# A change to a kernel

A Trainium2 kernel in raw Bass for eight cores. Each change is traced through the code before it is run; then its result is given, and at the end why.

## The inputs

From the reference program:

~~~python
D_MODEL = 1024
BATCH = 1
SEQ = 512
DEPTH = 1
DEC_BATCH = 1
DEC_SEQ = 32
PAST_LEN = 1024
CHUNK = 64
EPS = 1e-6
H_A = 8
Q_LORA = 384
KV_LORA = 256
NOPE = 64
ROPE = 32
V_A = 64
ROPE_THETA = 10000.0
Q_BLOCK = 128
MLA_SCALE = (NOPE + ROPE) ** -0.5
H_B = 8
DH_B = 64
BAND_PREV = 8
BAND = (BAND_PREV + 1) * CHUNK
WINDOW_B = BAND_PREV * CHUNK
REL_CLIP = 256
BAND_SCALE = DH_B ** -0.5
PEER_HEADS = 8
N_KEYS = 128
N_EXPERTS = N_KEYS * N_KEYS
D_KEY = 256
TOPK = 16
PEER_BLOCK = 128
PLE_DIM = 256
IN_SPLITS = (Q_LORA, KV_LORA, ROPE, H_B * DH_B, H_B * DH_B, H_B * DH_B, D_MODEL, D_MODEL)
IN_COLS = sum(IN_SPLITS)
kernel_name = "hybrid_mla_band_peer_stream_step"
_drawn_inputs = setup_inputs
def setup_inputs(seed: int = 0) -> dict:
    key = jax.random.key(seed)
    ks = iter(jax.random.split(key, 40))
    nrm = lambda shape, s=1.0: jax.random.normal(next(ks), shape, jnp.float32) * s
    gain = lambda shape: 1.0 + nrm(shape, 0.05)
    wb = min(WINDOW_B, PAST_LEN)
    return {
        "x_prompt": nrm((BATCH, SEQ, D_MODEL)),
        "x_sample": nrm((DEC_BATCH, DEC_SEQ, D_MODEL)),
        "cache_latent": nrm((DEPTH, DEC_BATCH, PAST_LEN, KV_LORA)),
        "cache_krope": nrm((DEPTH, DEC_BATCH, PAST_LEN, ROPE)),
        "cache_band_k": nrm((DEPTH, DEC_BATCH, wb, H_B, DH_B)),
        "cache_band_v": nrm((DEPTH, DEC_BATCH, wb, H_B, DH_B)),
        "p_prompt": nrm((DEPTH, BATCH, SEQ, PLE_DIM)),
        "p_sample": nrm((DEPTH, DEC_BATCH, DEC_SEQ, PLE_DIM)),
        "g_mix": gain((DEPTH, D_MODEL)),
        "w_in": nrm((DEPTH, D_MODEL, IN_COLS), D_MODEL ** -0.5),
        "g_q_lora": gain((DEPTH, Q_LORA)),
        "g_kv_lora": gain((DEPTH, KV_LORA)),
        "w_uq": nrm((DEPTH, Q_LORA, H_A * (NOPE + ROPE)), Q_LORA ** -0.5),
        "w_uk": nrm((DEPTH, KV_LORA, H_A, NOPE), KV_LORA ** -0.5),
        "w_uv": nrm((DEPTH, KV_LORA, H_A, V_A), KV_LORA ** -0.5),
        "rel_bias": nrm((DEPTH, H_B, 2 * REL_CLIP + 1), 0.1),
        "w_a_proj": nrm((DEPTH, H_A * V_A, D_MODEL), (H_A * V_A) ** -0.5),
        "w_b_proj": nrm((DEPTH, H_B * DH_B, D_MODEL), (H_B * DH_B) ** -0.5),
        "w_out": nrm((DEPTH, D_MODEL, D_MODEL), D_MODEL ** -0.5),
        "g_ffn": gain((DEPTH, D_MODEL)),
        "w_query": nrm((DEPTH, D_MODEL, PEER_HEADS * D_KEY), D_MODEL ** -0.5),
        "sub_keys": nrm((DEPTH, PEER_HEADS, 2, N_KEYS, D_KEY // 2), (D_KEY // 2) ** -0.5),
        "expert_u": nrm((DEPTH, N_EXPERTS, D_MODEL), D_MODEL ** -0.5),
        "expert_v": nrm((DEPTH, N_EXPERTS, D_MODEL), 0.5),
        "g_ple": gain((DEPTH, D_MODEL)),
        "w_ple_gate": nrm((DEPTH, D_MODEL, D_MODEL), D_MODEL ** -0.5),
        "w_ple_proj": nrm((DEPTH, PLE_DIM, D_MODEL), PLE_DIM ** -0.5),
        "g_final": gain((D_MODEL,)),
    }
def setup_inputs(seed=0):
    import zlib
    import numpy as np
    out = dict(_drawn_inputs(seed))
    spreads = {}
    factors = {'g_q_lora': 4.268, 'rel_bias': 3.13, 'g_ple': 6.317}
    for name, (base, spread) in spreads.items():
        noise = np.random.default_rng([zlib.crc32(name.encode()), seed]).standard_normal(out[name].shape)
        drawn = base * np.exp(spread * noise) if base else spread * noise
        out[name] = __import__('jax').numpy.asarray(drawn.astype(out[name].dtype))
    for name, factor in factors.items():
        out[name] = (out[name] * factor).astype(out[name].dtype)
    return out
~~~

## The kernel

This version passes the check below. Parts that the changes do not touch are left out, as marked.

~~~python
from contextlib import ExitStack
import numpy as np
import concourse.bass as bass
from concourse import mybir
F32 = mybir.dt.float32
F32R = mybir.dt.float32r
U32 = mybir.dt.uint32
ALU = mybir.AluOpType
ACT = mybir.ActivationFunctionType
AXX = mybir.AxisListType.X
AXXY = mybir.AxisListType.XY
CORES = 8
P = 128
D = 1024
KD = D // P
SEQ, SAMP, PAST = 512, 32, 1024
T = SEQ + SAMP
H2 = T // 2
CH = SEQ // CORES
OS = SAMP // CORES
R = CH + OS
OWN = SEQ - CH
QL, KVL, NOPE, ROPE = 384, 256, 64, 32
HEADS, PAIRS = 8, 4
NQ, NC = QL // P, KVL // P
LATW = KVL + 2 * ROPE
LATU = KVL + ROPE
LATQ = LATU // 4
MLA_SCALE = float(NOPE + ROPE) ** -0.5
BAND_SCALE = 0.125
# ... lines 31 to 37 stand in the diff
EPS = 1e-6
TT = 5
KB = PAST // P + 1
# ... lines 41 to 43 left out
SLOTS, SLOT = 5, 4096
C_IDENT, C_ONES, C_IOTA, C_PAIR, C_PAIRS, C_EPS, C_END = 0, 128, 256, 272, 400, 404, 405
G_MIX, G_Q, G_PLE, G_FFN, G_END = 0, 8, 11, 19, 27
PANELS = [("latent", 1), ("bk", 3), ("cq", 2), ("gate0", 4), ("up", 0), ("gate1", 1), ("bq", 2), ("gate2", 4), ("gate3", 1),
          ("bv", 0), ("mla_cache", 2), ("uv_bias", 4), ("band_cache", 3), ("a_proj", 1), ("b_proj", 0), ("out0", 2),
          ("out1", 4), ("query0", 1), ("query1", 3), ("query2", 0), ("query3", 2), ("ple0", 4)]
SLOT_OF = dict(PANELS)
# ... lines 51 to 57 left out
SAMPLE_UNIT = 3
# ... lines 59 to 66 left out
def schedule():
# ... lines 68 to 75 left out
    for u, first, end in ((1, 0, 8), (2, 9, 19), (3, 19, 30), (4, 31, 42)):
        for j in range(ROUTE_PARTS):
            beside[first + j * (end - first) // ROUTE_PARTS].append(("part", u, j))
    first = items.index((SAMPLE_UNIT + 1, 0))
# ... lines 80 to 92 left out
def accumulate(nc, out, pairs):
    n = len(pairs)
    for j, (lhs, rhs) in enumerate(pairs):
        last = nc.tensor.matmul(out, lhs, rhs, start=j == 0, stop=j == n - 1)
    return last
def layer(nc, d):
    with ExitStack() as outer:
        named = {}
        def S(name):
            if name not in named:
                named[name] = outer.enter_context(nc.semaphore(name))
            return named[name]
        def sb(c, name, shape, dtype=F32):
            return c.enter_context(nc.sbuf_tensor(name, shape, dtype))
        ps = outer.enter_context(nc.psum_tensor("banks", [P, 8, 512], F32))
        with ExitStack() as c:
            ring = sb(c, "ring", [P, SLOTS, SLOT])
        ring_low = sb(outer, "ring_low", [P, SLOTS, SLOT], F32R)
        const = sb(outer, "const", [P, C_END])
# ... lines 112 to 114 left out
        small = sb(outer, "small", [P, 72])
        spare = sb(outer, "spare", [1, 8])
        with ExitStack() as c:
# ... lines 118 to 129 left out
            prob = sb(c, "prob", [P, PAIRS, SEQ])
# ... lines 131 to 137 left out
            bandK = sb(c, "bandK", [P, PAIRS, T])
# ... lines 139 to 144 left out
            cTs = sb(c, "cTs", [P, NC, SAMP])
            kr4 = sb(c, "kr4", [P, TT, P])
            krT = sb(c, "krT", [P, SEQ])
            krS = sb(c, "krS", [P, MLAK])
            mask = sb(c, "mask", [P, SEQ])
            block_of = sb(c, "block_of", [P, PAIRS])
            qrP = sb(c, "qrP", [P, 2, CH])
            qrS = sb(c, "qrS", [P, SR])
            qlP = sb(c, "qlP", [P, NC, HEADS, CH])
            qlS = sb(c, "qlS", [P, NC, HEADS, OS])
            qbT = sb(c, "qbT", [P, PAIRS, CH])
# ... lines 156 to 163 stand in the diff
                oL = sb(late, "oL", [P, NC, HEADS, R])
            def in_place(tile, shape, letters):
                flat = tile.rearrange(f"p {letters} -> p ({letters})") if letters else tile
                return flat[:, 0:shape[0] * shape[1]].rearrange("p (c t) -> p c t", c=shape[0])
            mergedT, xgT = in_place(cT[:, :, :], (KD, R), "f k"), in_place(qlP[:, :, :, :], (KD, R), "f h t")
            oAT, oBT = in_place(mask[:, :], (PAIRS, R), ""), in_place(krT[:, :], (PAIRS, R), "")
            h_high = sb(c, "h_high", [P, KD, T], F32R)
            w_high = sb(c, "w_high", [P, KD, 512], F32R)
        with ExitStack() as c:
# ... lines 173 to 189 left out
            total = sb(c, "total", [P, 2])
# ... lines 191 to 215 left out
        def slot_in(name):
            before = [n for n, s in PANELS[1:] if s == SLOT_OF[name]]
            return S(f"slot_in{SLOT_OF[name]}"), 16 * (before.index(name) + 1)
        def panel(name, k, n, first=0):
            return ring[:, SLOT_OF[name], first:first + k * n].rearrange("p (k n) -> p k n", k=k)
        latw = panel("latent", KD, LATU)
        x_in = [panel(name, 2, T, first) for name, first in X_SLOTS]
        uqn, uqr = panel("up", NQ, 512), panel("up", NQ, 512, 1536)
        ukT = panel("up", PAIRS, KVL, 3072)
# ... lines 225 to 231 stand in the diff
        items = [s[1:] for s in steps if s[0] == "pick"]
        sr = slice(CH, R)
# ... lines 234 to 242 left out
        def columns(bank, n, width=R):
# ... lines 244 to 246 left out
        def unit_rows(j):
            return P if j < PAIRS else SR
# ... lines 249 to 252 left out
        with nc.Block("layer") as block:
            @block.sync
            def _(sp):
                def load(tile, name, sem):
                    sp.dma_start(tile, d[name]).then_inc(S(sem), 16)
                def load_panel(name):
                    before = [n for n, s in PANELS if s == SLOT_OF[name]]
# ... lines 260 to 267 stand in the diff
                    sp.dma_start(x_in[i], d["xT"][:, 2 * i:2 * i + 2, :]).then_inc(S(f"x_in{i}"), 16)
                    cut = slice(2 * i, 2 * i + 2)
                    sp.dma_start(latw[:, cut, :], latent_rows[:, cut, 0:LATU]).then_inc(S(f"x_in{i}"), 16)
                load(const[:, :], "consts", "const_in")
# ... lines 272 to 276 left out
                sp.wait_ge(S("squared"), KD)
                sp.wait_ge(S("high_ready"), KD)
                sp.wait_ge(S("tail_ready"), KD)
                sp.wait_ge(S("low_ready"), KD)
                for name in ("up", "gate1", "bq"):
                    load_panel(name)
                load(krS[:, 0:PAST], "cache_krT", "tables_in")
                load(mask[:, :], "mask", "tables_in")
# ... lines 285 to 290 stand in the diff
                sp.wait_ge(S("krope_ready"), 1)
                sp.dma_start(d["o_krope"][0:CH, :], kr4[CH:P, 3, 0:ROPE]).then_inc(S("own_out"), 16)
                sp.dma_start(d["o_krope"][CH:R, :], kr4[0:OS, 4, 0:ROPE]).then_inc(S("own_out"), 16)
                sp.dma_start(d["o_kept"], d["band_kept"]).then_inc(S("results_out"), 16)
                for name in ("mla_cache", "uv_bias", "band_cache", "a_proj"):
                    load_panel(name)
                sp.wait_ge(S("bandK_in"), 2 * PAIRS)
                sp.dma_start(d["o_bk"], bandK[:, :, OWN:OWN + R]).then_inc(S("own_out"), 16)
                sp.wait_ge(S("bandV_in"), TT + 3)
                sp.dma_start(d["o_bv"][0:CH, :], bandV[CH:P, 3, :]).then_inc(S("own_out"), 16)
                sp.dma_start(d["o_bv"][CH:R, :], bandV[0:OS, 4, :]).then_inc(S("own_out"), 16)
# ... lines 302 to 307 left out
                sp.wait_ge(S("prob_turned"), 2 * PAIRS)
                sp.wait_ge(S("own_out"), 16 * 7)
# ... lines 310 to 315 left out
                sp.wait_ge(S("sample_y_ready"), 1)
                sp.dma_start(d["o_y"][sr, :], y_sample[sr, :]).then_inc(S("results_out"), 16)
                sp.wait_ge(S("y_ready"), 1)
                for n in range(2):
                    sp.dma_start(d["o_y"][0:CH, HALF * n:HALF * (n + 1)], y2[CH * n:CH * (n + 1), :]).then_inc(S("results_out"), 16)
                sp.wait_ge(S("results_out"), 64)
            @block.gpsimd
            def _(pool):
                nc.gpsimd.memset(lat[:, 4, :], 0.0).then_inc(S("pool_step"), 1)
                nc.gpsimd.memset(qbS[:, :], 0.0).then_inc(S("pool_step"), 1)
                pool.wait_ge(S("pool_step"), 2)
                nc.gpsimd.memset(block_of[:, :], 0.0).then_inc(S("pool_step"), 1)
                pool.wait_ge(S("pool_step"), 3)
# ... lines 329 to 334 stand in the diff
                    nc.gpsimd.tensor_scalar(h_tail[:, c, :], x_of(c)[:, OWN:T], gain[:, G_MIX + c:G_MIX + c + 1], None, ALU.mult
                                            ).then_inc(S("tail_ready"), 1)
                for n, name in ((2, "bk"), (4, "bv")):
# ... lines 338 to 340 left out
                    nc.gpsimd.tensor_tensor(low(name)[:, W_CUT:KD, :], panel(name, KD, 512)[:, W_CUT:KD, :],
                                            w_high[:, W_CUT:KD, :].bitcast(F32), ALU.subtract).then_inc(S("tail_ready"), 1)
                pool.wait_ge(S("tables_in"), 16 * 3)
                pool.wait_ge(S("bandV_out"), TT)
                nc.gpsimd.tensor_tensor(xgT[:, :, :], xT[:, :, :], gain[:, G_FFN:G_FFN + KD].unsqueeze(2).to_broadcast([P, KD, R]),
                                        ALU.mult).then_inc(S("pool_step"), 1)
                pool.wait_ge(S("hfT_in"), KD)
                pool.wait_ge(S("own_out"), 16 * 7)
                nc.gpsimd.memset(qTS[:, :, :], 0.0).then_inc(S("pool_step"), 1)
                nc.gpsimd.tensor_copy(spread[:, :, :].rearrange("p c (a t) -> p c a t", t=OS),
                                      hfT[:, :, CH:R].unsqueeze(2).to_broadcast([P, KD, SR, OS])).then_inc(S("pool_step"), 1)
# ... lines 352 to 360 left out
            def _(pe):
                def await_panel(name):
                    pe.wait_ge(*slot_in(name))
                def turned(out, tile, n):
                    return nc.tensor.transpose(out, tile, const[0:n, C_IDENT:C_IDENT + n])
# ... lines 366 to 508 left out
                turned(ps[:, 7, NC * SAMP:(NC + 1) * SAMP], kr4[0:SAMP, 4, :], SAMP).then_inc(S("c_turned"), 1)
# ... lines 510 to 521 left out
                for j in range(PAIRS):
                    two = slice(2 * j, 2 * j + 2)
                    for f in range(NC):
                        nc.tensor.matmul(ps[:, MLA_BANK[j], :], qlP[:, f, two, :].rearrange("p h t -> p (h t)"), cT[:, f, :],
                                         start=f == 0, stop=False)
                for j in range(PAIRS):
# ... lines 528 to 535 stand in the diff
                    last.then_inc(S("prob_turned"), 1)
# ... lines 537 to 555 stand in the diff
                    turn_prob(j, 5 + j % 2)
                pe.wait_ge(S("bandV_in"), TT + 3)
                for j in range(PAIRS):
                    if j == 2:
                        pe.wait_ge(S("mla_exp"), 5)
                    for hh in range(2):
# ... lines 562 to 577 stand in the diff
                    for a in range(4):
                        nc.tensor.matmul(ps[32 * a:32 * a + SR, 6, 0:KVL], probTS[:, 2 * a + k, :], mc[:, 2 * a + k, :],
                                         start=k == 0, stop=k == 1 and a > 0)
                nc.tensor.matmul(ps[0:SR, 6, 0:KVL], probTS[0:SAMP, KB - 1, :], lat[0:SAMP, 4, 0:KVL], start=False, stop=True
                                 ).then_inc(S("sample_mixed"), 1)
                prompt_mix(1)
                pe.wait_ge(S("oS_in"), 1)
                for f in range(NC):
# ... lines 586 to 600 stand in the diff
                    last = accumulate(nc, ps[r, 5, (hd // 2) * R:(hd // 2 + 1) * R],
                                      [(uv[:, f, hd * 64:(hd + 1) * 64], oL[:, f, hd, :]) for f in range(NC)])
                last.then_inc(S("oA_out"), 1)
                for j in range(2, PAIRS):
# ... lines 605 to 615 stand in the diff
                    r = slice(64 * (hd % 2), 64 * (hd % 2) + 64)
                    last = accumulate(nc, ps[r, 7, (hd // 2) * CH:(hd // 2 + 1) * CH],
# ... lines 618 to 623 stand in the diff
                                 ).then_inc(S("sample_mixed"), 1)
                await_panel("a_proj")
# ... lines 626 to 631 stand in the diff
                        for p in range(PAIRS):
                            last = turned(ps[:, 5, p * P:(p + 1) * P], oS[:, p * P:(p + 1) * P], P)
                        last.then_inc(S("oS_turned"), 1)
                await_panel("b_proj")
# ... lines 636 to 643 left out
                await_panel("out0")
                await_panel("out1")
# ... lines 646 to 655 left out
                def rows_in(sample):
                    if not sample:
                        pe.wait_ge(S("x_ready"), 4)
                    for c in range(KD // 2):
                        for n in range(2):
# ... lines 661 to 663 left out
                                out, rows = ps[64 * n:64 * n + 64, 0, c * P:(c + 1) * P], xT[:, 4 * n + c, 0:CH]
                            nc.tensor.matmul(out, rows, const[:, C_IDENT:C_IDENT + P], start=c == 0, stop=False)
# ... lines 666 to 672 stand in the diff
                            last = nc.tensor.matmul(out, spread[:, c, :], ident, start=True, stop=True)
                        else:
# ... lines 675 to 687 left out
                def query_of(j):
                    await_panel(f"query{j}")
# ... lines 690 to 810 left out
            def _(act):
                def copy(out, src, sem, scale=1.0):
                    nc.scalar.activation(out, src, ACT.Copy, scale=scale).then_inc(S(sem), 1)
                count = [0]
                def done(ins):
                    count[0] += 1
                    ins.then_inc(S("scalar_step"), 1)
                def after():
                    act.wait_ge(S("scalar_step"), count[0])
# ... lines 820 to 850 left out
                for t in range(TT):
# ... lines 852 to 855 left out
                    else:
                        for a in range(4):
                            r = slice(32 * a, 32 * a + SAMP)
                            part = nc.scalar.activation(lat[0:SAMP, t, LATQ * a:LATQ * (a + 1)], ps[r, 2 + t, 0:LATQ], ACT.Copy,
                                                        scale=rcol[r, t:t + 1])
# ... lines 861 to 879 left out
                for i in (0, 2):
                    act.wait_ge(S("qlat_out"), i + 1)
                    for tile, cols, sem in ((qlP, slice(0, CH), "qlP_in"), (qlS, slice(CH, R), "qlS_in")):
# ... lines 883 to 892 left out
                act.wait_ge(*slot_in("bv"))
                act.wait_ge(S("bandK_out"), 2 * PAIRS)
                for cut in (slice(0, W_CUT), slice(W_CUT, KD)):
                    nc.scalar.activation(w_high[:, cut, :], panel("bv", KD, 512)[:, cut, :], ACT.Copy).then_inc(S("high_ready"), 1)
# ... lines 897 to 904 left out
                for a in range(4):
                    copy(bandV[0:SAMP, TT - 1, a * P:(a + 1) * P], quarter[32 * a:32 * a + SAMP, :], "bandV_in")
                for j in range(PAIRS):
# ... lines 908 to 929 stand in the diff
                    act.wait_ge(S("o_out"), f + 1)
                    copy(oL[:, f, :, 0:CH], ps[:, 4 + f, :].rearrange("p (h t) -> p h t", h=HEADS), "oL_in")
# ... lines 932 to 934 left out
                copy(probT[:, :, 0:P], ps[:, 2, :].rearrange("p (b r) -> p b r", b=4), "probT_even_in")
                act.wait_ge(S("oA_out"), 1)
# ... lines 937 to 942 stand in the diff
                def sample_step(j):
                    if j in (1, 7):
# ... lines 945 to 948 left out
                        nc.scalar.activation(small[sr, roots:roots + 1], small[sr, sums:sums + 1], ACT.Sqrt,
                                             bias=const[sr, C_EPS:C_EPS + 1], scale=1.0 / D).then_inc(S("sample_rooted"), 1)
                    if j == 5:
                        act.wait_ge(S("sample_inverted"), 4)
                        act.wait_ge(S("sample_gate_out"), 1)
                        for a in range(4):
                            r = slice(32 * a, 32 * a + OS)
                            nc.scalar.activation(gate_sample[sr, 2 * P * a:2 * P * (a + 1)], ps[r, 4, 0:2 * P], ACT.Sigmoid,
                                                 scale=small[r, 45:46]).then_inc(S("sample_gate_in"), 1)
# ... lines 958 to 961 left out
                for step in steps:
                    j = step[1]
                    if step[0] == "query_copy":
# ... lines 965 to 971 stand in the diff
                        n = routed_rows(j)
                        act.wait_ge(S("route_scored"), j + 1)
# ... lines 974 to 1025 left out
            def _(dve):
                tensor_tensor, tensor_scalar, tensor_copy = nc.vector.tensor_tensor, nc.vector.tensor_scalar, nc.vector.tensor_copy
                count = [0]
                def done(ins):
                    count[0] += 1
                    ins.then_inc(S("vector_step"), 1)
                def after():
                    dve.wait_ge(S("vector_step"), count[0])
# ... lines 1034 to 1105 left out
                tensor_tensor(qrP[:, :, :], turned_q[:, 0, :, 0:CH], turned_q[:, 1, :, 0:CH], ALU.add).then_inc(S("qrope_ready"), 1)
                done(tensor_tensor(turned_q[:, 0, :, CH:R], turned_q[:, 0, :, CH:R], turned_q[:, 1, :, CH:R], ALU.add))
                after()
                dve.wait_ge(S("pool_step"), 7)
# ... lines 1110 to 1114 left out
                for i in (1, 3):
                    dve.wait_ge(S("qlat_out"), i + 1)
                    for tile, cols, sem in ((qlP, slice(0, CH), "qlP_in"), (qlS, slice(CH, R), "qlS_in")):
# ... lines 1118 to 1121 left out
                dve.wait_ge(S("pool_step"), 2)
# ... lines 1123 to 1129 left out
                dve.wait_ge(S("tables_in"), 16 * 3)
                tensor_copy(cTs[:, :, :], columns(7, NC, SAMP)).then_inc(S("cTs_in"), 1)
# ... lines 1132 to 1189 stand in the diff
                for f in range(NC):
# ... lines 1191 to 1209 stand in the diff
                dve.wait_ge(S("oS_turned"), 2)
                for hh in range(2):
                    r = slice(64 * hh, 64 * hh + 64)
                    step = P + 2 * OS
                    own_heads = ps[r, 5:7, :].rearrange("p b c -> p (b c)")[:, 0:PAIRS * step].rearrange("p (q x) -> p q x", x=step)
                    nc.vector.tensor_reduce(oBT[r, :, CH:R], own_heads[:, :, OS * hh:OS * hh + P].rearrange(
                        "p q (a x) -> p q x a", x=SR)[:, :, 0:OS, :], AXX, ALU.add).then_inc(S("oBS_in"), 1)
                dve.wait_ge(S("a_out"), 2)
                done(tensor_tensor(gateT[:, 0, 4:KD, :], gateT[:, 0, 4:KD, :], columns(1, 4), ALU.mult))
                for n, (first, end) in enumerate(((0, 4), (4, 6), (6, KD))):
                    rows = slice(first, end)
                    dve.wait_ge(S("b_out"), n + 1)
# ... lines 1222 to 1228 stand in the diff
                        nc.vector.scalar_tensor_tensor(hfT[:, m, :], ps[:, *OUT_AT[m]], gain[:, G_FFN + m:G_FFN + m + 1],
                                                       xgT[:, m, :], ALU.mult, ALU.add).then_inc(S("hfT_in"), 1)
                for n, (first, end) in enumerate(((0, 4), (4, 6), (6, 7), (7, KD))):
# ... lines 1232 to 1408 left out
def kernel(**inputs):
# ... lines 1410 to 1432 left out
    every["mla_cache"] = np.concatenate([tiled(np.ascontiguousarray(lat.T)), tiled(lat)], 1)
# ... lines 1434 to 1451 left out
    const = np.zeros((P, C_END), np.float32)
# ... lines 1453 to 1473 left out
    for core in range(CORES):
# ... lines 1475 to 1485 left out
        turned = np.zeros((TT * P, 2 * ROPE), np.float32)
# ... lines 1487 to 1491 left out
        m["mask"] = np.tile(np.where(later, np.float32(NEG), np.float32(0.0)), (P, 1))
        bias = rel[:, np.clip(own[:, None] - prompt[None], -clip, clip) + clip]
        bias[:, :, later] = NEG
        bias = bias.reshape(PAIRS, 2, CH, SEQ).transpose(1, 2, 0, 3).reshape(P, -1)
        keyS = np.concatenate([PAST - WIN + np.arange(WIN), positions[order[SEQ:]]])
        biasS = np.zeros((P, BANDK), np.float32)
        biasS[:SR] = rel[:, np.clip(positions[ownS][:, None] - keyS[None], -clip, clip) + clip].reshape(SR, BANDK)
        m["uv_bias"] = np.concatenate([tiled(v["w_uv"][0].reshape(KVL, HEADS * 64)), bias, biasS], 1)
# ... lines 1500 to 1521 left out
~~~

## The check

Each version is built for the chip and then run in the instruction-level simulator with its race detector on. The run must end, and the outputs must be finite and agree with the reference within bounds. A version can fail by a data race, a semaphore race, a deadlock, NaN or inf, wrong values, a read of memory that it has not written, or a refusal by the build. The simulator fills memory that was never written with NaN and refuses most reads of bytes that still belong to an earlier tile. The race detector takes semaphore waits and drains, with what follows from them, as order. Queue order serves between TensorE's matmuls and transposes, except in the row-tile case below; on another engine it does not order a compute instruction's write after an earlier compute instruction's read, whatever the distance. It also counts as data races, when nothing orders them, two engines on one PSUM bank and 32-partition quadrant, reads included; two matmuls from different row tiles of one tiling mode into one bank and quadrant; and two Pool instructions in which different Q7 cores both read or both write the same 16 partitions, the cores being counted from each operand's start partition. A wait on an engine's compute instruction covers its earlier compute instructions. Most reads of SBUF or PSUM bytes last written under another tensor's name are refused, padding included.

## Change 1, to the kernel above

~~~diff
--- before.py
+++ after.py
@@ -31,7 +31,7 @@
 WIN = 512
 BANDK = WIN + SAMP
 MLAK = PAST + SAMP
-MLA3 = MLAK // 3
+MLAR, BANDR = PAST // 4, WIN // 4
 SR = HEADS * OS
 NEG = -1e30
 REMOVED = -3e38
@@ -156,8 +156,13 @@
             qbS = sb(c, "qbS", [P, PAIRS * 40])
             h_tail = sb(c, "h_tail", [P, KD, T - OWN])
             gateT = sb(c, "gateT", [P, 2, KD, R])
+            same_row = sb(c, "same_row", [P, P])
+            merge = sb(c, "merge", [P, 2, 8])
+            peaks = sb(c, "peaks", [1, 5, SR])
+            removed = sb(c, "removed", [1, SAMP])
+            biasS = sb(c, "biasS", [P, BANDR + SAMP])
             with ExitStack() as late:
-                probS = sb(late, "probS", [SR, MLAK])
+                probS = sb(late, "probS", [P, MLAR + SAMP])
                 probT = sb(late, "probT", [P, 4, SEQ])
                 probTS = sb(late, "probTS", [P, KB, SR])
                 oS = sb(late, "oS", [P, 512])
@@ -225,7 +230,6 @@
         mcT, mc = panel("mla_cache", NC, PAST), panel("mla_cache", PAST // P, KVL, 2048)
         uv = panel("uv_bias", NC, 512)
         bias = panel("uv_bias", PAIRS, SEQ, 1024)
-        biasS = panel("uv_bias", 1, BANDK, 3072)
         bcK, bcV = panel("band_cache", PAIRS, WIN), panel("band_cache", 4, 512, 2048)
         ple_gate = [panel("ple0", KD, HALF), ple1]
         steps = schedule()
@@ -260,8 +264,8 @@
                     if name != before[0]:
                         for sem, value in USED[before[before.index(name) - 1]]:
                             sp.wait_ge(S(sem), value)
-                    width = d[name].shape[1]
-                    sp.dma_start(ring[:, SLOT_OF[name], 0:width], d[name]).then_inc(slot_in(name)[0], 16)
+                    width = 3072 if name == "uv_bias" else d[name].shape[1]
+                    sp.dma_start(ring[:, SLOT_OF[name], 0:width], d[name][:, 0:width]).then_inc(slot_in(name)[0], 16)
                 load(gain[:, :], "gains", "gain_in")
                 latent_rows = d["latent"].rearrange("p (c n) -> p c n", c=KD)
                 for i in range(4):
@@ -285,6 +289,11 @@
                 sp.dma_start(xT[:, :, :], d["xT"][:, :, OWN:OWN + R]).then_inc(S("tables_in"), 16)
                 for name in ("gate2", "gate3", "bv"):
                     load_panel(name)
+                sp.wait_ge(S("pool_step"), 9)
+                for a in range(4):
+                    first = 3072 + BANDR * a
+                    sp.dma_start(biasS[SR * a:SR * (a + 1), 0:BANDR], d["uv_bias"][0:SR, first:first + BANDR]).then_inc(S("bias_in"), 16)
+                sp.dma_start(biasS[0:SR, BANDR:BANDR + SAMP], d["uv_bias"][0:SR, 3072 + WIN:3072 + BANDK]).then_inc(S("bias_in"), 16)
                 sp.wait_ge(S("latent_ready"), TT)
                 sp.dma_start(d["o_latent"][0:CH, :], lat[CH:P, 3, 0:KVL]).then_inc(S("own_out"), 16)
                 sp.dma_start(d["o_latent"][CH:R, :], lat[0:OS, 4, 0:KVL]).then_inc(S("own_out"), 16)
@@ -329,6 +338,10 @@
                 for j in range(PAIRS):
                     nc.gpsimd.memset(block_of[ROPE * j:ROPE * (j + 1), j:j + 1], 1.0).then_inc(S("pool_step"), 1)
                 pool.wait_ge(S("pool_step"), 7)
+                nc.gpsimd.memset(removed[:, :], NEG).then_inc(S("pool_step"), 1)
+                pool.wait_ge(S("pool_step"), 8)
+                nc.gpsimd.memset(biasS[:, :], 0.0).then_inc(S("pool_step"), 1)
+                pool.wait_ge(S("pool_step"), 9)
                 pool.wait_ge(S("gain_in"), 16)
                 for c in range(KD):
                     pool.wait_ge(S(f"x_in{c // 2}"), 32)
@@ -528,8 +541,40 @@
                     r = slice(ROPE * j, ROPE * (j + 1))
                     nc.tensor.matmul(ps[:, MLA_BANK[j], :], qrP[r, :, :].rearrange("p h t -> p (h t)"), krT[r, :],
                                      start=False, stop=True).then_inc(S("scored"), 1)
+                await_panel("mla_cache")
+                pe.wait_ge(S("tables_in"), 16 * 3)
+                pe.wait_ge(S("gate_in"), 3)
+                for s, (q, keys_of) in enumerate([(qlS[:, f].rearrange("p h t -> p (h t)"), mcT[:, f, :]) for f in range(NC)]
+                                                 + [(qrS[:, :], krS[:, 0:PAST])]):
+                    for a in range(4):
+                        nc.tensor.matmul(ps[32 * a:32 * a + SR, 3, 0:MLAR], q, keys_of[:, MLAR * a:MLAR * (a + 1)],
+                                         start=s == 0, stop=s == NC)
+                accumulate(nc, ps[0:SR, 3, MLAR:MLAR + SAMP], [(qlS[:, f].rearrange("p h t -> p (h t)"), cTs[:, f, :]) for f in range(NC)]
+                           + [(qrS[:, :], krS[:, PAST:MLAK])])
+                def no_new_keys(bank, first):
+                    for a in range(1, 4):
+                        last = nc.tensor.matmul(ps[32 * a:32 * a + SR, bank, first:first + SAMP], const[0:1, C_ONES:C_ONES + SR],
+                                                removed[:, :], start=True, stop=True)
+                    return last
+                no_new_keys(3, MLAR).then_inc(S("scored"), 1)
+                def join_step(n, step, bank):
+                    if step == 0:
+                        pe.wait_ge(S("sample_peaked"), n + 1)
+                        last = nc.tensor.matmul(ps[0:1, bank, 0:P], merge[:, n, 0:1], const[:, C_IDENT:C_IDENT + P], start=True, stop=True)
+                    elif step == 1:
+                        pe.wait_ge(S("peak_joined"), n + 1)
+                        last = nc.tensor.matmul(ps[:, bank, P:P + 1], peaks[:, 1:5, :].rearrange("o a r -> o (a r)"),
+                                                const[0:1, C_ONES:C_ONES + 1], start=True, stop=True)
+                    else:
+                        pe.wait_ge(S("share_ready"), n + 1)
+                        last = nc.tensor.matmul(ps[:, bank, P + 1:P + 2], same_row[:, :], merge[:, n, 5:6], start=True, stop=True)
+                    last.then_inc(S("join_out"), 1)
                 for t in range(TT - 1):
                     band_values(t)
+                    if t == 0:
+                        pe.wait_ge(S("gate_in"), 4)
+                    if t < 3:
+                        join_step(0, t, 4)
                 def turn_prob(j, bank):
                     for b in range(4):
                         last = turned(ps[:, bank, b * P:(b + 1) * P], prob[:, j, b * P:(b + 1) * P], P)
@@ -537,19 +582,13 @@
                 for j in range(2):
                     pe.wait_ge(S("mla_ready"), j + 1)
                     turn_prob(j, 5 + j)
-                await_panel("mla_cache")
-                pe.wait_ge(S("tables_in"), 16 * 3)
-                pe.wait_ge(S("mla_peaked"), 4)
-                pe.wait_ge(S("gate_in"), 4)
-                for j in range(3):
-                    for k0, k1 in ((j * MLA3, min((j + 1) * MLA3, PAST)), (PAST, MLAK)):
-                        if k0 == PAST and j < 2:
-                            continue
-                        keys_of = [mcT[:, f, k0:k1] if k0 < PAST else cTs[:, f, :] for f in range(NC)]
-                        last = accumulate(nc, ps[0:SR, 2 + j, k0 - j * MLA3:k1 - j * MLA3],
-                                          [(qlS[:, f].rearrange("p h t -> p (h t)"), keys_of[f]) for f in range(NC)]
-                                          + [(qrS[:, :], krS[:, k0:k1])])
-                last.then_inc(S("scored"), 1)
+                def turn_sample(bank, blocks, width, count):
+                    pe.wait_ge(S(count), 5)
+                    for b in range(blocks):
+                        turned(ps[:, bank, b * P:(b + 1) * P], probS[:, b * P:(b + 1) * P], P)
+                    turned(ps[0:SAMP, bank, width:width + SR], probS[0:SR, width:width + SAMP], SR).then_inc(S("probS_turned"), 1)
+                pe.wait_ge(S("mla_peaked"), 3)
+                turn_sample(7, 2, MLAR, "mla_exp")
                 for j in range(2, PAIRS):
                     pe.wait_ge(S("mla_ready"), j + 1)
                     pe.wait_ge(S(("probT_even_in", "probT_odd_in")[j % 2]), 1)
@@ -562,16 +601,12 @@
                         r = slice(64 * hh, 64 * hh + 64)
                         last = nc.tensor.matmul(ps[r, j, :], qbT[r, j, :], bandK[r, j, 0:SEQ], start=True, stop=True)
                     last.then_inc(S("band_scored"), 1)
-                pe.wait_ge(S("mla_ready"), 5)
-                for b in range(KB):
-                    n = min(P, MLAK - b * P)
-                    last = turned(ps[0:n, 7, b * SR:(b + 1) * SR], probS[:, b * P:b * P + n], SR)
-                last.then_inc(S("probS_turned"), 1)
                 def prompt_mix(f):
                     accumulate(nc, ps[:, 4 + f, :], [(lat[:, b, f * P:(f + 1) * P], probT[:, b, :]) for b in range(4)]
                                ).then_inc(S("o_out"), 1)
                 pe.wait_ge(S("probT_even_in"), 2)
                 pe.wait_ge(S("probT_odd_in"), 2)
+                pe.wait_ge(S("sample_weighed"), 1)
                 prompt_mix(0)
                 pe.wait_ge(S("probTS_in"), 1)
                 for k in range(2):
@@ -586,15 +621,19 @@
                     last = turned(ps[:, 6, f * P:(f + 1) * P], oS[:, f * P:(f + 1) * P], P)
                 last.then_inc(S("oS_turned"), 1)
                 await_panel("band_cache")
-                accumulate(nc, ps[0:SR, 7, :], [(qbS[:, SR * p:SR * (p + 1)], bcK[:, p, :]) for p in range(PAIRS)])
-                pe.wait_ge(S("oLS_in"), 1)
-                accumulate(nc, ps[0:SR, 6, KVL:KVL + SAMP], [(qbS[:, SR * p:SR * (p + 1)], bandK[:, p, SEQ:T]) for p in range(PAIRS)]
-                           ).then_inc(S("band_scored"), 1)
+                for p in range(PAIRS):
+                    for a in range(4):
+                        nc.tensor.matmul(ps[32 * a:32 * a + SR, 7, 0:BANDR], qbS[:, SR * p:SR * (p + 1)],
+                                         bcK[:, p, BANDR * a:BANDR * (a + 1)], start=p == 0, stop=p == PAIRS - 1)
+                accumulate(nc, ps[0:SR, 7, BANDR:BANDR + SAMP], [(qbS[:, SR * p:SR * (p + 1)], bandK[:, p, SEQ:T]) for p in range(PAIRS)])
+                no_new_keys(7, BANDR).then_inc(S("band_scored"), 1)
                 for j in range(2):
                     pe.wait_ge(S("band_ready"), j + 1)
                     pe.wait_ge(S("biased"), 3 + j)
                     turn_prob(j, 2 + j)
+                join_step(1, 0, 1)
                 await_panel("uv_bias")
+                pe.wait_ge(S("oLS_in"), 1)
                 pe.wait_ge(S("oL_in"), 2)
                 for hd in range(HEADS):
                     r = slice(64 * (hd % 2), 64 * (hd % 2) + 64)
@@ -605,11 +644,9 @@
                     pe.wait_ge(S("band_ready"), j + 1)
                     pe.wait_ge(S(("probT_even_in", "probT_odd_in")[j % 2]), 3)
                     turn_prob(j, 2 + j % 2)
-                pe.wait_ge(S("band_ready"), 5)
-                for b in range(5):
-                    n = min(P, BANDK - b * P)
-                    last = turned(ps[0:n, 6, b * SR:(b + 1) * SR], probS[:, b * P:b * P + n], SR)
-                last.then_inc(S("probS_turned"), 1)
+                join_step(1, 1, 1)
+                pe.wait_ge(S("oLS_in"), 1)
+                turn_sample(6, 1, BANDR, "band_exp")
                 pe.wait_ge(S("probT_even_in"), 4)
                 pe.wait_ge(S("probT_odd_in"), 4)
                 for hd in range(HEADS):
@@ -618,6 +655,7 @@
                                       [(bandV[:, b, hd * 64:(hd + 1) * 64], probT[:, b, hd * CH:(hd + 1) * CH]) for b in range(4)])
                 last.then_inc(S("oB_out"), 1)
                 pe.wait_ge(S("probTS_in"), 2)
+                join_step(1, 2, 1)
                 for a in range(4):
                     nc.tensor.matmul(ps[32 * a:32 * a + SR, 4, :], probTS[:, a, :], bcV[:, a, :], start=True, stop=a > 0)
                 nc.tensor.matmul(ps[0:SR, 4, :], probTS[0:SAMP, 4, :], bandV[0:SAMP, 4, :], start=False, stop=True
@@ -626,6 +664,8 @@
                 pe.wait_ge(S("oAT_in"), 1)
                 w = panel("a_proj", PAIRS, D)
                 for n in range(2):
+                    if n == 1:
+                        pe.wait_ge(S("sample_weighed"), 2)
                     columns_out(n, w, oAT, 4, 512 * n).then_inc(S("a_out"), 1)
                     if n == 0:
                         pe.wait_ge(S("oS_in"), 2)
@@ -666,7 +706,7 @@
                 def repeat(s):
                     if s:
                         pe.wait_ge(S("rep_in"), 1)
-                        pe.wait_ge(S("pool_step"), 10)
+                        pe.wait_ge(S("pool_step"), 12)
                     for c in range(KD):
                         out, ident = ps[:, 4 + c // 4, (c % 4) * P:(c % 4 + 1) * P], const[:, C_IDENT:C_IDENT + P]
                         if s:
@@ -908,22 +948,26 @@
                     act.wait_ge(S("mla_peaked"), j + 1)
                     nc.scalar.activation(prob[:, j, :], prob[:, j, :], ACT.Exp, bias=small[:, 24 + j:25 + j], scale=MLA_SCALE,
                                          accum_out=small[:, 32 + j:33 + j]).then_inc(S("mla_exp"), 1)
+                act.wait_ge(S("sample_peaked"), 1)
+                nc.scalar.activation(probS[:, :], ps[:, 3, 0:MLAR + SAMP], ACT.Exp, bias=merge[:, 0, 1:2], scale=MLA_SCALE,
+                                     accum_out=merge[:, 0, 2:3]).then_inc(S("mla_exp"), 1)
+                def range_weight(n, scale):
+                    act.wait_ge(S("peak_apart"), n + 1)
+                    nc.scalar.activation(merge[:, n, 4:5], merge[:, n, 3:4], ACT.Exp, scale=scale).then_inc(S("range_weight"), 1)
                 for t in range(TT - 1):
                     values_in(t)
+                    if t == 1:
+                        range_weight(0, MLA_SCALE)
                 def even_in(j):
                     act.wait_ge(S("prob_turned"), j + 1)
                     copy(probT[:, :, j * P:(j + 1) * P], ps[:, 5, :].rearrange("p (b r) -> p b r", b=4), "probT_even_in")
                 even_in(0)
-                act.wait_ge(S("mla_peaked"), 5)
-                nc.scalar.activation(probS[:, :].rearrange("p (a b) -> p a b", a=3), ps[0:SR, 2:5, 0:MLA3], ACT.Exp,
-                                     bias=small[0:SR, 28:29], scale=MLA_SCALE, accum_out=small[0:SR, 36:37]
-                                     ).then_inc(S("mla_exp"), 1)
                 even_in(2)
                 def band_softmax(j):
-                    act.wait_ge(S("band_peaked"), j + 1)
-                    tile, n = (prob[:, j, :], P) if j < PAIRS else (probS[:, 0:BANDK], SR)
-                    nc.scalar.activation(tile, tile, ACT.Exp, bias=small[0:n, 24 + j:25 + j],
-                                         accum_out=small[0:n, 32 + j:33 + j]).then_inc(S("band_exp"), 1)
+                    act.wait_ge(*((S("band_peaked"), j + 1) if j < PAIRS else (S("sample_peaked"), 2)))
+                    tile, shift, total = ((prob[:, j, :], small[:, 24 + j:25 + j], small[:, 32 + j:33 + j]) if j < PAIRS else
+                                          (probS[:, 0:BANDR + SAMP], merge[:, 1, 0:1], merge[:, 1, 2:3]))
+                    nc.scalar.activation(tile, tile, ACT.Exp, bias=shift, accum_out=total).then_inc(S("band_exp"), 1)
                 for j in range(2):
                     band_softmax(j)
                 for f in range(NC):
@@ -937,6 +981,7 @@
                 copy(oAT[:, :, :], columns(5, PAIRS), "oAT_in")
                 act.wait_ge(S("prob_turned"), PAIRS + 3)
                 copy(probT[:, :, 2 * P:3 * P], ps[:, 2, :].rearrange("p (b r) -> p b r", b=4), "probT_even_in")
+                range_weight(1, 1.0)
                 act.wait_ge(S("oB_out"), 1)
                 copy(oBT[:, :, 0:CH], columns(7, PAIRS, CH), "oB_in")
                 fetch_table(ACT.Sqrt, 0)
@@ -965,7 +1010,7 @@
                         act.wait_ge(S("query_out"), j + 1)
                         by_head = ps[:, 2 + j % 2, 0:4 * R].rearrange("p (h s t) -> p h s t", h=2, s=2)
                         copy(qT[:, j, :, :].rearrange("p s (h t) -> p h s t", h=2), by_head[:, :, :, 0:CH], "qT_in")
-                        act.wait_ge(S("pool_step"), 9)
+                        act.wait_ge(S("pool_step"), 11)
                         copy(qTS[:, :, 72 * j:72 * j + 72].rearrange("p s (h x) -> p h s x", x=36)[:, :, :, 0:OS],
                              by_head[:, :, :, CH:R], "qTS_in")
                     elif step[0] == "score_copy":
@@ -1132,58 +1177,76 @@
                 tensor_copy(krS[:, PAST:MLAK], ps[:, 7, NC * SAMP:(NC + 1) * SAMP]).then_inc(S("cTs_in"), 1)
                 band_key(7)
                 values_low("bv", 3)
+                dve.wait_ge(S("const_in"), 16)
+                done(nc.vector.tensor_reduce(same_row[:, 0:SR], const[:, C_IDENT:C_IDENT + P].rearrange("p (a r) -> p r a", a=4),
+                                             AXX, ALU.add))
+                after()
+                done(tensor_copy(same_row[:, SR:P].rearrange("p (a r) -> p a r", a=3),
+                                 same_row[:, 0:SR].unsqueeze(1).to_broadcast([P, 3, SR])))
                 def latent_peak(j):
                     dve.wait_ge(S("scored"), j + 1)
-                    n = unit_rows(j)
-                    if j < PAIRS:
-                        done(tensor_tensor(prob[:, j, :], ps[:, (5, 6, 7, 2)[j], :], mask[:, :], ALU.add))
-                        after()
-                    src, axes = (prob[:, j, :], AXX) if j < PAIRS else (ps[0:SR, 2:5, 0:MLA3], AXXY)
-                    done(nc.vector.tensor_reduce(small[0:n, 48 + j:49 + j], src, axes, ALU.max, negate=True))
-                    after()
-                    tensor_scalar(small[0:n, 24 + j:25 + j], small[0:n, 48 + j:49 + j], MLA_SCALE, None, ALU.mult
+                    done(tensor_tensor(prob[:, j, :], ps[:, (5, 6, 7, 2)[j], :], mask[:, :], ALU.add))
+                    after()
+                    done(nc.vector.tensor_reduce(small[:, 48 + j:49 + j], prob[:, j, :], AXX, ALU.max, negate=True))
+                    after()
+                    tensor_scalar(small[:, 24 + j:25 + j], small[:, 48 + j:49 + j], MLA_SCALE, None, ALU.mult
                                   ).then_inc(S("mla_peaked"), 1)
                 def scale(j, tile, prefix):
                     dve.wait_ge(S(f"{prefix}_exp"), j + 1)
-                    n = unit_rows(j)
-                    done(nc.vector.reciprocal(small[0:n, 54 + j:55 + j], small[0:n, 32 + j:33 + j]))
-                    after()
-                    tensor_scalar(tile, tile, small[0:n, 54 + j:55 + j], None, ALU.mult).then_inc(S(f"{prefix}_ready"), 1)
+                    done(nc.vector.reciprocal(small[:, 54 + j:55 + j], small[:, 32 + j:33 + j]))
+                    after()
+                    tensor_scalar(tile, tile, small[:, 54 + j:55 + j], None, ALU.mult).then_inc(S(f"{prefix}_ready"), 1)
+                def join_peaks(n, bank):
+                    dve.wait_ge(S("join_out"), 3 * n + 1)
+                    done(nc.vector.tensor_reduce(peaks[:, 0, :], ps[0:1, bank, 0:P].rearrange("o (a r) -> o r a", a=4), AXX, ALU.min))
+                    after()
+                    tensor_copy(peaks[:, 1:5, :], peaks[:, 0:1, :].to_broadcast([1, 4, SR])).then_inc(S("peak_joined"), 1)
+                def peaks_apart(n, bank):
+                    dve.wait_ge(S("join_out"), 3 * n + 2)
+                    tensor_tensor(merge[:, n, 3:4], ps[:, bank, P:P + 1], merge[:, n, 0:1], ALU.subtract).then_inc(S("peak_apart"), 1)
+                def share(n):
+                    dve.wait_ge(S("range_weight"), n + 1)
+                    tensor_tensor(merge[:, n, 5:6], merge[:, n, 4:5], merge[:, n, 2:3], ALU.mult).then_inc(S("share_ready"), 1)
+                def weigh_ranges(n, bank):
+                    dve.wait_ge(S("join_out"), 3 * n + 3)
+                    done(nc.vector.reciprocal(merge[:, n, 6:7], ps[:, bank, P + 1:P + 2]))
+                    after()
+                    tensor_tensor(merge[:, n, 7:8], merge[:, n, 4:5], merge[:, n, 6:7], ALU.mult).then_inc(S("sample_weighed"), 1)
                 for j in range(PAIRS):
                     latent_peak(j)
+                dve.wait_ge(S("scored"), 5)
+                done(nc.vector.tensor_reduce(merge[:, 0, 0:1], ps[:, 3, 0:MLAR + SAMP], AXX, ALU.max, negate=True))
+                after()
+                tensor_scalar(merge[:, 0, 1:2], merge[:, 0, 0:1], MLA_SCALE, None, ALU.mult).then_inc(S("sample_peaked"), 1)
                 for j in range(PAIRS):
                     scale(j, prob[:, j, :], "mla")
+                join_peaks(0, 4)
+                peaks_apart(0, 4)
+                share(0)
+                weigh_ranges(0, 4)
                 def odd_in(j):
                     dve.wait_ge(S("prob_turned"), j + 1)
                     tensor_copy(probT[:, :, j * P:(j + 1) * P], ps[:, 6, :].rearrange("p (b r) -> p b r", b=4)
                                 ).then_inc(S("probT_odd_in"), 1)
                 odd_in(1)
-                latent_peak(PAIRS)
+                dve.wait_ge(S("probS_turned"), 1)
+                tensor_copy(probTS[:, 0:KB - 1, :].rearrange("p (a k) r -> p k a r", k=2),
+                            ps[:, 7, 0:2 * P].rearrange("p (k a r) -> p k a r", k=2, a=4))
+                tensor_copy(probTS[0:SAMP, KB - 1, :], ps[0:SAMP, 7, MLAR:MLAR + SR]).then_inc(S("probTS_in"), 1)
                 odd_in(3)
-                scale(PAIRS, probS[:, :], "mla")
                 dve.wait_ge(*slot_in("uv_bias"))
                 def band_peak(j):
                     dve.wait_ge(S("band_scored"), j + 1)
-                    n = unit_rows(j)
-                    if j < PAIRS:
-                        tile = prob[:, j, :]
-                        tensor_tensor(tile, ps[:, j, :], bias[:, j, :], ALU.add).then_inc(S("biased"), 1)
-                    else:
-                        tile = probS[:, 0:BANDK]
-                        tensor_tensor(probS[:, 0:WIN], ps[0:SR, 7, :], biasS[0:SR, 0, 0:WIN], ALU.add)
-                        tensor_tensor(probS[:, WIN:BANDK], ps[0:SR, 6, KVL:KVL + SAMP], biasS[0:SR, 0, WIN:BANDK], ALU.add
-                                      ).then_inc(S("biased"), 1)
+                    tensor_tensor(prob[:, j, :], ps[:, j, :], bias[:, j, :], ALU.add).then_inc(S("biased"), 1)
                     dve.wait_ge(S("biased"), j + 1)
-                    nc.vector.tensor_reduce(small[0:n, 24 + j:25 + j], tile, AXX, ALU.max, negate=True).then_inc(S("band_peaked"), 1)
+                    nc.vector.tensor_reduce(small[:, 24 + j:25 + j], prob[:, j, :], AXX, ALU.max, negate=True
+                                            ).then_inc(S("band_peaked"), 1)
                 for j in range(2):
                     band_peak(j)
-                dve.wait_ge(S("probS_turned"), 1)
-                tensor_copy(probTS[:, 0:KB - 1, :], ps[:, 7, 0:(KB - 1) * SR].rearrange("p (b r) -> p b r", r=SR))
-                tensor_copy(probTS[0:SAMP, KB - 1, :], ps[0:SAMP, 7, (KB - 1) * SR:KB * SR]).then_inc(S("probTS_in"), 1)
                 for j in range(2, PAIRS):
                     band_peak(j)
                 dve.wait_ge(S("sample_mixed"), 1)
-                tensor_copy(oS[:, 0:KVL], ps[:, 6, 0:KVL]).then_inc(S("oS_in"), 1)
+                tensor_scalar(oS[:, 0:KVL], ps[:, 6, 0:KVL], merge[:, 0, 7:8], None, ALU.mult).then_inc(S("oS_in"), 1)
                 for j in range(2):
                     scale(j, prob[:, j, :], "band")
                 dve.wait_ge(S("oS_turned"), 1)
@@ -1191,19 +1254,30 @@
                     last = nc.vector.tensor_reduce(oL[:, f, :, CH:R], ps[:, 6, f * P:(f + 1) * P].rearrange(
                         "p (a h t) -> p h t a", a=4, t=OS), AXX, ALU.add)
                 last.then_inc(S("oLS_in"), 1)
+                dve.wait_ge(S("band_scored"), PAIRS + 1)
+                dve.wait_ge(S("bias_in"), 16 * 5)
+                tensor_tensor(probS[:, 0:BANDR + SAMP], ps[:, 7, 0:BANDR + SAMP], biasS[:, :], ALU.add).then_inc(S("biased"), 1)
+                dve.wait_ge(S("biased"), PAIRS + 1)
+                done(nc.vector.tensor_reduce(merge[:, 1, 0:1], probS[:, 0:BANDR + SAMP], AXX, ALU.max, negate=True))
+                after()
+                tensor_copy(merge[:, 1, 1:2], merge[:, 1, 0:1]).then_inc(S("sample_peaked"), 1)
                 for j in range(2, PAIRS):
                     scale(j, prob[:, j, :], "band")
-                band_peak(PAIRS)
-                scale(PAIRS, probS[:, 0:BANDK], "band")
-                for j in range(1, PAIRS, 2):
+                join_peaks(1, 1)
+                def band_odd_in(j):
                     dve.wait_ge(S("prob_turned"), PAIRS + j + 1)
                     tensor_copy(probT[:, :, j * P:(j + 1) * P], ps[:, 3, :].rearrange("p (b r) -> p b r", b=4)
                                 ).then_inc(S("probT_odd_in"), 1)
+                band_odd_in(1)
+                band_odd_in(3)
+                peaks_apart(1, 1)
                 dve.wait_ge(S("probS_turned"), 2)
-                tensor_copy(probTS[:, 0:4, :], ps[:, 6, 0:4 * SR].rearrange("p (b r) -> p b r", r=SR))
-                tensor_copy(probTS[0:SAMP, 4, :], ps[0:SAMP, 6, 4 * SR:5 * SR]).then_inc(S("probTS_in"), 1)
+                tensor_copy(probTS[:, 0:4, :], ps[:, 6, 0:P].rearrange("p (b r) -> p b r", r=SR))
+                tensor_copy(probTS[0:SAMP, 4, :], ps[0:SAMP, 6, BANDR:BANDR + SR]).then_inc(S("probTS_in"), 1)
+                share(1)
+                weigh_ranges(1, 1)
                 dve.wait_ge(S("sample_mixed"), 2)
-                tensor_copy(oS[:, :], ps[:, 4, :]).then_inc(S("oS_in"), 1)
+                tensor_scalar(oS[:, :], ps[:, 4, :], merge[:, 1, 7:8], None, ALU.mult).then_inc(S("oS_in"), 1)
                 dve.wait_ge(S("gate_in"), 4)
                 dve.wait_ge(S("a_out"), 1)
                 done(tensor_tensor(gateT[:, 0, 0:4, :], gateT[:, 0, 0:4, :], columns(0, 4), ALU.mult))
@@ -1222,7 +1296,7 @@
                     done(tensor_tensor(gateT[:, 1, rows, :], gateT[:, 1, rows, :], columns((2, 3, 4)[n], end - first), ALU.mult))
                     after()
                     tensor_tensor(mergedT[:, rows, :], gateT[:, 0, rows, :], gateT[:, 1, rows, :], ALU.add).then_inc(S("merged"), 1)
-                dve.wait_ge(S("pool_step"), 8)
+                dve.wait_ge(S("pool_step"), 10)
                 for n, (first, end) in enumerate(((0, 4), (4, 6), (6, 7), (7, KD))):
                     dve.wait_ge(S("out_out"), n + 1)
                     for m in range(first, end):
~~~

### Trace

1. The hunks in order.
   - Constants: `MLA3` goes; `MLAR = 256`, `BANDR = 128`.
   - Tiles: `same_row`, `merge`, `peaks`, `removed`, `biasS` are added; `probS` becomes [128, 288].
   - SP: `uv_bias` is cut to 3072 columns; five DMAs fill `biasS` on `bias_in`.
   - Pool: two memsets; later `pool_step` counts rise by 2.
   - PE: sample MLA scores go to bank 3 before the `band_values` loop; `join_step` uses bank 4, later bank 1; `turn_sample` uses bank 7, later bank 6; band sample scores go to bank 7 in four quadrants.
   - ACT: the sample exp moves before `values_in`; `range_weight` is added.
   - DVE: peak joining, shares, `weigh_ranges`, and scaled `oS` copies.

2. Pool counts. Seven steps precede the new memsets: 2 + 1 + 4. `removed` makes 8, `biasS` 9, `xgT` 10, `qTS` 11, `spread` 12. The waits read 9 (SP), 10 (DVE), 11 (ACT) and 12 (PE). All agree.

3. `biasS` bytes. The memset covers [128, 160] and SP waits `pool_step` 9. For a=0 the DMA writes rows 0:32 from columns 3072:3200; for a=3 rows 96:128 from 3456:3584. The fifth writes rows 0:32, columns 128:160, from 3584:3616. DVE waits `bias_in` 80 = 16·5. Rows 32:128 keep zero there and gain NEG from `no_new_keys`. Every byte is written first.

4. Bank 3 groups. With s = 0, 1, 2, each quadrant a has start at s=0 and stop at s=2, columns 0:256. Then quadrant 0 columns 256:288 start a new group. The Trainium skill's PSUM page says `first_mm` clears only bits, over bank × written quadrants. The first groups are complete, so their data stays. `no_new_keys` then writes quadrants 1 to 3, columns 256:288, from K=1 operands on partition 0. 96 + 32 = 128 is in bounds, and no second row tile of the same mode meets it in this bank.

5. Arithmetic of the join. `merge[...,0]` is −max per range. Step 0 makes it a [1,128] row; `min` over a gives −global max for each of 32 rows; step 1 spreads it to 128 partitions. Column 3 is max_a − gmax ≤ 0, column 4 its exp, column 5 times the range sum. `same_row[p,m]` is 1 where p%32 = m%32, so step 2 yields the total. Column 7 is exp over total. Is NEG dangerous? exp of about −1e29 is 0, and each range has real keys. Finite.

6. Transposed layout. Column block k of `probS` transposes to columns (k a r) of bank 7. The copy puts it at `probTS` index 2a+k, keys 256a+128k, matching `mc[:, 2 * a + k, :]`. For band, `probTS[:, a, :]` matches `bcV[:, a, :]`. New keys sit in rows 0:32 only. Values agree.

7. Can the joins deadlock? `join_step(0,0)` waits `sample_peaked` 1, which DVE raises after `scored` 5, already issued. `range_weight(0)` stands after `values_in(1)` and needs step 1, issued after `band_values(1)`. Step 2 follows `band_values(2)` and needs the share from that weight. `weigh_ranges(0,4)` precedes `odd_in(1)`, whose input needs only `mla_ready` 2, raised earlier. No cycle shows.

8. Bank reuse. Bank 7 for `turn_sample` waits `mla_peaked` 3, which covers `latent_peak(2)`. `prompt_mix(0)` on bank 4 waits `sample_weighed` 1. Band bank 2 and bank 3 wait `mla_exp` 5, now the sample exp, which is behind the DVE peak. Bank 6 waits `oLS_in`. Bank 1 in `columns_out` for n=1 waits `sample_weighed` 2. These close.

9. What bytes does the moved exp write? `probS` is the first tile of `late`. `late` closes, and then `h_high = sb(c, "h_high", [P, KD, T], F32R)` and `w_high` are allocated. With scoped allocation they take the bytes that `late` gave back. `late` holds 1152 + 8192 + 1152 + 2048 + 4352 = 16896 bytes; `h_high` takes 8·544·4 = 17408. So `probS`, bytes 0:1152, lies on `h_high[:, 0, 0:288]`.

10. Who reads `h_high` last? ACT fills `w_high` from panel `bv`, DVE runs `values_low("bv", 3)`, and `band_values(t)` for t = 0..3 forms the value rows. Its body is left out. The high/low split and the full-width `h_high` indicate that it takes 128 tokens of `h_high` per t: t=1 would read chunk 0 tokens 128:256, t=2 tokens 256:384.

11. Was that ordered before? The old exp waited `mla_peaked` 5, behind `scored` 5, and PE issued that after the whole `band_values` loop. The increment sat behind all `h_high` reads. ACT's old sample exp also followed every `values_in(t)`, as the first `probT` write still does.

12. Now the increment `no_new_keys(3, MLAR).then_inc(S("scored"), 1)` stands before the loop. The chain is `scored` 5 → DVE peak → `sample_peaked` 1 → ACT `activation(probS[:, :], ...)`. No link waits on `bandV_out` or on any matmul of the loop. Does `join_step` hold PE back? Step 0 waits `sample_peaked` 1 only, so `band_values(1)` and the exp are both free once DVE finishes. ACT comes to `values_in(0)` only after issuing the exp. This stays open: an ACT write of [128, 288] against PE reads of the same bytes for t=1 and t=2, and even t=0.

13. The other `late` writes remain behind the loop: `probTS` behind `probS_turned` 1, `probT` behind `prob_turned`. Only `probS` lost its order.

14. Forecast. The scheme's arithmetic, counts and banks hold. The fault is the early sample exp landing on `h_high` while the band values are still being formed. No printed wait orders it, so the race detector should report it on any schedule; a refused read of `h_high` bytes now named `probS` is the alternative form. The hidden body of `band_values` is the remaining doubt.

Verdict before the run: it fails with a data race (chance of passing: 22 in 100).

### Result

The version failed with a data race.

~~~text
RaceCondition: Single-core race (core 0)
WRITE(probS) without proper synchronization with prior op READ(h_high) which is PE instruction #867, but this WRITE is only synchronized with PE instructions through #850.
Prior Instruction I-1407 :  PE Matmult wait:S[low_ready]>=10 out=[dt.float32@banks_set:[[4096, 128], [1, 512]]] in=[dt.float32r@ring_low_set:[[20480, 128], [1, 512]], dt.float32r@h_high_set:[[4352, 128], [1, 128]]] start_tensor_calc=False stop_tensor_calc=False tile_size=(128, 128) tile_position=(0, 0) 
Current Instruction I-2761 : ACT Activation wait:S[sample_peaked]>=1 out=[dt.float32@probS_set:[[288, 128], [1, 288]], dt.float32@merge_set+2:[[16, 128], [1, 1]]] in=[dt.float32@banks_set+1536:[[4096, 128], [1, 288]], dt.float32@merge_set+1:[[16, 128], [1, 1]], 0.10206207261596575, 0] func=ActivationFunctionType.Exp  update:S[mla_exp]++1
~~~

## Trying a fix

Steps 9 to 12 found this. The prior matmul reads `h_high` as PE instruction #867; the current ACT exp, I-2761, writes `probS` with PE order only through #850, what `sample_peaked` supplies. It must follow every `values_in(t)`, with its weight and `join_step(0, 2, 4)` behind it.

~~~diff
--- before.py
+++ after.py
@@ -574,5 +574,5 @@
                     if t == 0:
                         pe.wait_ge(S("gate_in"), 4)
-                    if t < 3:
+                    if t < 2:
                         join_step(0, t, 4)
                 def turn_prob(j, bank):
@@ -588,4 +588,5 @@
                         turned(ps[:, bank, b * P:(b + 1) * P], probS[:, b * P:(b + 1) * P], P)
                     turned(ps[0:SAMP, bank, width:width + SR], probS[0:SR, width:width + SAMP], SR).then_inc(S("probS_turned"), 1)
+                join_step(0, 2, 4)
                 pe.wait_ge(S("mla_peaked"), 3)
                 turn_sample(7, 2, MLAR, "mla_exp")
@@ -949,7 +950,4 @@
                     nc.scalar.activation(prob[:, j, :], prob[:, j, :], ACT.Exp, bias=small[:, 24 + j:25 + j], scale=MLA_SCALE,
                                          accum_out=small[:, 32 + j:33 + j]).then_inc(S("mla_exp"), 1)
-                act.wait_ge(S("sample_peaked"), 1)
-                nc.scalar.activation(probS[:, :], ps[:, 3, 0:MLAR + SAMP], ACT.Exp, bias=merge[:, 0, 1:2], scale=MLA_SCALE,
-                                     accum_out=merge[:, 0, 2:3]).then_inc(S("mla_exp"), 1)
                 def range_weight(n, scale):
                     act.wait_ge(S("peak_apart"), n + 1)
@@ -957,6 +955,8 @@
                 for t in range(TT - 1):
                     values_in(t)
-                    if t == 1:
-                        range_weight(0, MLA_SCALE)
+                act.wait_ge(S("sample_peaked"), 1)
+                nc.scalar.activation(probS[:, :], ps[:, 3, 0:MLAR + SAMP], ACT.Exp, bias=merge[:, 0, 1:2], scale=MLA_SCALE,
+                                     accum_out=merge[:, 0, 2:3]).then_inc(S("mla_exp"), 1)
+                range_weight(0, MLA_SCALE)
                 def even_in(j):
                     act.wait_ge(S("prob_turned"), j + 1)
~~~

`values_in(3)` likely waits for the last value matmul, so the exp then follows all `h_high` reads. `range_weight` stays behind the exp and covers its sum. Step 2 leaves the loop, where it would deadlock, yet precedes `turn_prob(3)`, which needs `odd_in(1)`. Counts and space do not change. The risk is a hidden use of bank 3 by `band_values`, or a later fault that the race hid; a pass is more likely than not. Chance of passing: 73 in 100.

The patched version failed with a data race.

~~~text
RaceCondition: Single-core race (core 0)
READ(merge) without proper synchronization with prior op WRITE(merge) which is DVE instruction #128, but this READ is only synchronized with DVE instructions through #127.
Prior Instruction I-3346 : DVE TensorTensor wait:S[vector_step]>=32 out=[dt.float32@merge_set+15:[[16, 128], [1, 1]]] in=[dt.float32@merge_set+12:[[16, 128], [1, 1]], dt.float32@merge_set+14:[[16, 128], [1, 1]]] op=AluOpType.mult  update:S[sample_weighed]++1
[cut]
~~~

### A second try, on top of the first

The first cause held: the `h_high` race is gone, and a fault it hid now shows. `merge` has 16 columns, so the prior write, DVE instruction #128, fills offset 15 from 12 and 14: `merge[:, 1, 7:8]` in `weigh_ranges(1, 1)`. The reading instruction is cut. The printed reader is `tensor_scalar(oS[:, :], ps[:, 4, :], merge[:, 1, 7:8], ...)`, which change 1 added. It waits `sample_mixed` 2, whose matmuls follow `join_step(1, 2, 1)` but not `sample_weighed` 2; PE waits for that count only before the second `columns_out`. VectorE's program order does not cover the scalar, so DVE has to wait for its own `sample_weighed` 2. Range 0 needs nothing: `sample_mixed` 1 follows `prompt_mix(0)`, behind `sample_weighed` 1. The other `merge` and `peaks` reads on DVE have `after()` or a covering count.

~~~diff
--- before.py
+++ after.py
@@ -1278,4 +1278,5 @@
                 weigh_ranges(1, 1)
                 dve.wait_ge(S("sample_mixed"), 2)
+                dve.wait_ge(S("sample_weighed"), 2)
                 tensor_scalar(oS[:, :], ps[:, 4, :], merge[:, 1, 7:8], None, ALU.mult).then_inc(S("oS_in"), 1)
                 dve.wait_ge(S("gate_in"), 4)
~~~

The wait names the increment of the very write in the message, which DVE issues earlier without needing anything later, so it orders the scalar and cannot deadlock. No count or space changes. What remains is the stretch after this point, which no run has reached: the shifted `pool_step` counts of 10, 11 and 12 agree with the printed memsets, and the later bank uses are mostly unchanged, so a further hidden fault is possible but less likely than a pass. Chance of passing: 81 in 100.

The patched version passed the check.

The pass, with the new message of the first patch's run, bears out both faults; the patched version was not run on a chip. The later place of the exp and the added wait on `sample_weighed` are both real order, so the patch cures. The sample exp gives up its place beside the band values, and `join_step(0, 2, 4)` leaves the loop. `values_in(3)` is one step more than the 288 shared tokens likely need, and its body was guessed at. The last run differs from the one before by one wait, so it tests that wait alone; it also supports the reader that was inferred, since the message was cut. The hunks of the first patch were not tested apart.

## Why change 1 failed

The deciding rule is in the code and the check's text: tiles of `late` share bytes with `h_high`, allocated after it closes, and between two engines only waits and drains are order. Before change 1, `scored` 5 came after the `band_values` loop and protected the bytes.

The second rule: VectorE's queue does not make an earlier result safe to read, here as a scalar operand. A wait or an explicit drain must cover that write.

A chip would be exposed too. The Trainium skill's overview calls unsynchronised access to the same memory by independent engines a real hazard, and an early exp would replace operands of the band values. Not run on a chip.

The trace in hindsight. The forecast of a data race was right, and steps 9 to 12 decided it. The sum in step 9 recounts to 16896 against 17408, and #867, a read of 128 columns of `h_high`, fits the `band_values` reads that step 10 guessed from left-out lines.

Step 7 is false in "whose input needs only `mla_ready` 2": in the failing version PE reaches that `turn_prob` after `join_step(0, 2, 4)`, which also waits `share_ready` 1. No cycle follows.

The trace missed the second fault, which the run of the first patch showed: no wait covered the write of `merge[:, 1, 7:8]` before the `oS` scaling. Step 8 followed `sample_weighed` for the reuse of banks, not for the scalar. The patched version waits for it on DVE.

To carry over. When a semaphore increment moves ahead of a loop, list the accesses that its count releases, and check them against the loop's accesses to the same bytes, whatever tile name those bytes carry. For a value made and then read on VectorE, a [P, 1] scalar included, look for a wait or an explicit drain that covers its own write.
